# A change to a kernel

A Trainium2 kernel in Tile. Each change is traced through the code before it is run; then its result is given, and at the end why.

## The inputs

From the reference program:

~~~python
D_MODEL = 1024
BATCH = 1
SEQ = 512
DEPTH = 1
MIX_WIDTH = D_MODEL
GLA_HEADS = 4
GLA_DV = MIX_WIDTH // 2 // GLA_HEADS
GLA_DK = GLA_DV // 2
GLA_GATE_RANK = 16
GLA_GATE_NORM = 16.0
GLA_CHUNK = 64
SWA_HEAD_DIM = 64
SWA_Q_HEADS = MIX_WIDTH // 2 // SWA_HEAD_DIM
SWA_KV_HEADS = 2
SWA_BLOCK = 128
SWA_WINDOW = 128
REL_BUCKETS = 32
REL_MAX_DIST = 128
D_FF = 4 * D_MODEL
NORM_EPS = 1e-6
COL_SIZES = (
    GLA_HEADS * GLA_DK,
    GLA_HEADS * GLA_DK,
    GLA_HEADS * GLA_DV,
    GLA_HEADS * GLA_DV,
    2 * GLA_GATE_RANK,
    SWA_Q_HEADS * SWA_HEAD_DIM,
    SWA_KV_HEADS * SWA_HEAD_DIM,
    SWA_KV_HEADS * SWA_HEAD_DIM,
)
IN_COLS = int(sum(COL_SIZES))
SPLITS = [int(s) for s in np.cumsum(COL_SIZES)[:-1]]
DEPTH_2 = 2
HEAD_DIM = 64
Q_HEADS = 8
KV_HEADS = 2
GROUP = Q_HEADS // KV_HEADS
ATTN_WIDTH = Q_HEADS * HEAD_DIM
KV_WIDTH = KV_HEADS * HEAD_DIM
WINDOW = 128
BLOCK = 128
POOL_WIDTH = D_MODEL - ATTN_WIDTH
POOL_WINDOWS = (2, 4, 8, 16)
CONV_K = 31
def setup_inputs(seed=0):
    out = dict(first_inputs(seed))
    for name, value in second_inputs(seed + 1).items():
        if name != "x":
            out[name + "_2"] = value
    return out
def setup_inputs(seed=0):
    import zlib
    import numpy as np
    out = dict(_drawn_inputs(seed))
    spreads = {}
    factors = {'gla_norm': 2.888,
     'swa_sink': 64.0,
     'norm_mix_post': 2.937,
     'norm_mlp_pre': 10.244,
     'norm_mlp_post': 13.203,
     'a_sinks_2': 24.874,
     'c_dw_b_2': 15.511,
     'c_ln_b_2': 48.02,
     'pre_norm_2': 2.671,
     'post_norm_2': 11.351,
     'b_pool_scale_2': 3.141,
     'c_ln_g_2': 18.327}
    for name, (base, spread) in spreads.items():
        noise = np.random.default_rng([zlib.crc32(name.encode()), seed]).standard_normal(out[name].shape)
        drawn = base * np.exp(spread * noise) if base else spread * noise
        out[name] = __import__('jax').numpy.asarray(drawn.astype(out[name].dtype))
    for name, factor in factors.items():
        out[name] = (out[name] * factor).astype(out[name].dtype)
    return out
~~~

## The kernel

This version passes the check below. Parts that the changes do not touch are left out, as marked.

~~~python
from contextlib import ExitStack
import concourse.bass as bass
import concourse.tile as tile
from concourse import mybir
from concourse._compat import with_exitstack
F32 = mybir.dt.float32
F32R = mybir.dt.float32r
U32 = mybir.dt.uint32
AF = mybir.ActivationFunctionType
ALU = mybir.AluOpType
AX = mybir.AxisListType
PSUM = bass.MemoryType.PSUM
DRAM = bass.MemoryType.DRAM
T = 512
D = 1024
EPS = 1e-6
PARTS = ((0, 256), (256, 256))
POOL_CONV = (0, 3)
C_IDENT, C_MF, C_MB, C_EDGE, C_SCAN = 0, 128, 256, 384, 448
C_CONST = 960
C_ALIBI = 2048
PSUM_BANKS = {"acc": 2, "s": 2, "tp": 2, "o": 1, "m": 1}
class Net:
    def __init__(self, ctx, tc):
        self.tc, self.nc = tc, tc.nc
        p = lambda name, bufs, **kw: ctx.enter_context(tc.tile_pool(name=name, bufs=bufs, **kw))
        self.const = p("const", 1)
        self.big = p("big", 13)
        self.wp = p("wp", 3)
        self.whp = p("whp", 4)
        self.tp = p("tp", 17)
        self.small = p("small", 4)
        self.dram = p("dram", 1, space=DRAM)
        self.psp = {t: p("ps_" + t, n, space=PSUM) for t, n in PSUM_BANKS.items()}
    def b8(self, dt=F32, name="b8"):
        return self.big.tile([128, 4, T], dt, tag="b8", name=name)
    def t2(self, shape=(128, T), dt=F32, name="t2"):
        return self.tp.tile(list(shape), dt, tag="t2", name=name)
    def ps(self, tag, shape=(128, T), name=None):
        return self.psp[tag].tile(list(shape), F32, tag=tag, name=name or "ps_" + tag)
    def xbuf(self):
        return Act([self.b8(F32R, "xh0"), self.b8(F32R, "xh1")], [self.b8(F32R, "xl0"), self.b8(F32R, "xl1")])
    def split_into(self, hi, lo, src):
        nc = self.nc
        nc.scalar.activation(out=hi, in_=src, func=AF.Copy)
        nc.vector.tensor_tensor(out=lo, in0=src, in1=hi.bitcast(F32), op=ALU.subtract)
    def unit(self, loads, width=256, paired=False):
        nc = self.nc
        with self.tc.high_priority():
            raw = self.wp.tile([128, 4, width], F32, tag="w", name="w")
            for dst, src in loads(raw):
                nc.sync.dma_start(out=dst, in_=src)
            hi = self.whp.tile([128, 4, width], F32R, tag="wh", name="wh")
            lo = self.whp.tile([128, 4, width], F32R, tag="wl", name="wl")
            if paired:
                split = lambda t, f: [t.rearrange(f, v=2, j=2)[:, :, :, i, :] for i in range(2)]
                rv = split(raw, "p k (v j d) -> p k v j d")
                hv, lv = (split(t, "p k (j v d) -> p k v j d") for t in (hi, lo))
            else:
                rv, hv, lv = [raw], [hi], [lo]
            for r, h, l in zip(rv, hv, lv):
                nc.scalar.activation(out=h, in_=r, func=AF.Copy)
                nc.vector.tensor_tensor(out=l, in0=r, in1=h.bitcast(F32), op=ALU.subtract)
        return hi, lo
    def slab(self, w, c0, r0=0, width=256, rows="n", cols="n"):
        us = []
        for kh in range(2):
            a = r0 + kh * 512
            def loads(raw, kh=kh, a=a):
                if rows == f"m{kh}":
                    for kv in range(2):
                        yield raw[kv * 64:(kv + 1) * 64], w[
                            a + kv * 256:a + (kv + 1) * 256, c0:c0 + width
                        ].rearrange("(j d) c -> d j c", d=64)
                elif cols == "p":
                    for kv in range(2):
                        yield raw[:, :, kv * 128:(kv + 1) * 128], w[
                            a:a + 512, c0 + kv * 256:c0 + kv * 256 + 128
                        ].rearrange("(k p) c -> p k c", p=128)
                else:
                    yield raw, w[a:a + 512, c0:c0 + width].rearrange("(k p) c -> p k c", p=128)
            us.append(self.unit(loads, width, cols == "p"))
        return us
    def fm(self, us, i, x, t0=0, nt=T, width=128):
        nc = self.nc
        ps = self.ps("acc", [width, nt])
        n = 0
        for k in range(8):
            hi, lo = us[k // 4]
            xh, xl = x.hi(k, t0, nt), x.lo(k, t0, nt)
            for a, b in ((hi, xh), (hi, xl), (lo, xh)):
                nc.tensor.matmul(out=ps, lhsT=a[:, k % 4, i * width:(i + 1) * width], rhs=b, start=n == 0, stop=n == 23)
                n += 1
        return ps
    def tm(self, us, x, tb, width=256):
        nc = self.nc
        ps = self.ps("acc", [128, width])
        n = 0
        for k in range(8):
            hi, lo = us[k // 4]
            xh, xl = x.hi(k, tb * 128, 128), x.lo(k, tb * 128, 128)
            for a, b in ((xh, hi), (xh, lo), (xl, hi)):
                nc.tensor.matmul(out=ps, lhsT=a, rhs=b[:, k % 4, :], start=n == 0, stop=n == 23)
                n += 1
        return ps
class Act:
    def __init__(self, h, l):
        self.h, self.l = h, l
    def hi(self, k, t0=0, nt=T):
        return self.h[k // 4][:, k % 4, t0:t0 + nt]
    def lo(self, k, t0=0, nt=T):
        return self.l[k // 4][:, k % 4, t0:t0 + nt]
class Norm:
    def __init__(self, net, eng=None):
        self.net, self.acc, self.seen = net, net.t2(name="nacc"), set()
        self.eng = eng or net.nc.vector
    def add(self, src, t0, nt):
        net, nc = self.net, self.net.nc
        acc = self.acc[:, t0:t0 + nt]
        first = [p for p in PARTS if t0 <= p[0] < t0 + nt and p not in self.seen]
        self.seen.update(first)
        if first:
            nc.scalar.activation(out=acc, in_=src, func=AF.Square)
        else:
            sq = net.t2([128, nt], name="sq")
            nc.scalar.activation(out=sq, in_=src, func=AF.Square)
            self.eng.tensor_tensor(out=acc, in0=acc, in1=sq, op=ALU.add)
    def finish(self, t0, nt):
        st = colsum(self.net, self.acc[:, t0:t0 + nt], nt)
        return spread(self.net, rsqrt_cols(self.net, st, nt // 128, 1.0 / D), nt)
def colsum(net, src, nt):
    nc = net.nc
    n = nt // 128
    st = net.ps("m", [128, n], name="st")
    for i in range(n):
        nc.tensor.matmul(out=st[:, i:i + 1], lhsT=src[:, i * 128:(i + 1) * 128], rhs=net.ones[:, 0:1],
                         start=True, stop=True)
    return st
def rsqrt_cols(net, src, n, scale):
    nc = net.nc
    r = net.small.tile([128, n], F32, tag=f"r{n}", name="r")
    nc.scalar.activation(out=r, in_=src, func=AF.Sqrt, scale=scale, bias=net.eps[:, 0:1])
    nc.vector.reciprocal(out=r, in_=r)
    return r
def spread(net, r, nt):
    nc = net.nc
    rb = net.ps("tp", [128, nt], name="rb")
    for i in range(nt // 128):
        nc.tensor.matmul(out=rb[:, i * 128:(i + 1) * 128], lhsT=r[:, i:i + 1].to_broadcast([128, 128]),
                         rhs=net.ident, start=True, stop=True)
    return rb
def attention(net, q, kt, v, bias, sink, nsink, span, done):
    nc = net.nc
    def scores(n, kv):
# ... lines 155 to 158 left out
        nm, den, es = (net.small.tile([128, 4], F32, tag=t, name=t) for t in ("nm", "den", "es"))
# ... lines 160 to 174 left out
        return ls, den, es, kb0, w
    def sums(n, kv, o, st):
        ls, den, es, kb0, w = st
        r = slice(kv * 64, kv * 64 + 64)
# ... lines 179 to 194 left out
    st = scores(*units[0])
    yield
    o = None
    for i, (n, kv) in enumerate(units):
# ... lines 199 to 205 left out
        yield
        st = nxt
def weave(main, side, per):
    due = 0.0
    for step in main:
        step()
        due += per
        while due >= 1.0:
            next(side, None)
            due -= 1.0
    for _ in side:
        pass
@with_exitstack
def net_kernel(ctx: ExitStack, tc: tile.TileContext, a, consts, onehot, out):
    nc = tc.nc
    net = Net(ctx, tc)
    const, small = net.const, net.small
    sync, pool = nc.sync, nc.gpsimd
    al = slice(0, 128)
    cs = const.tile([128, C_CONST], F32, name="cs")
    x_t = [net.b8(name="x_t"), net.b8(name="x_t")]
    x_d = a["x"][0]
    xv = [x_t[tb // 2].rearrange("p a t -> p (a t)")[:, (tb % 2) * D:(tb % 2 + 1) * D] for tb in range(4)]
    names = [("norm_mix_pre", a["norm_mix_pre"][0:1, :]), ("norm_mix_post", a["norm_mix_post"][0:1, :]),
# ... lines 230 to 232 left out
             ("ln_g", a["c_ln_g_2"][0:1, :]), ("ln_b", a["c_ln_b_2"][0:1, :])]
    rows0 = net.t2([8, 128], name="rows0")
    nc.scalar.dma_start(out=cs[:, C_IDENT:C_IDENT + 128], in_=consts[:, C_IDENT:C_IDENT + 128])
    nc.scalar.dma_start(out=rows0, in_=names[0][1].rearrange("o (k p) -> (o k) p", p=128))
    for tb in range(4):
        sync.dma_start(out=xv[tb], in_=x_d[tb * 128:(tb + 1) * 128, :])
    net.ident = cs[:, C_IDENT:C_IDENT + 128]
# ... lines 240 to 243 left out
    net.ones = const.tile([128, 2], F32, name="ones")
    nc.vector.memset(net.ones, 1.0)
    net.eps = const.tile([128, 1], F32, name="eps")
    nc.vector.memset(net.eps, EPS)
    vec = const.tile([128, 96], F32, name="vec")
# ... lines 249 to 255 left out
    ss = const.tile([128, 4], F32, name="ss")
    X = net.xbuf()
    xp = [net.ps(t, name="xT") for t in ("acc", "acc", "s", "s", "tp", "tp", "o", "m")]
    for tb in range(4):
# ... lines 260 to 262 left out
        gk = g("norm_mix_pre", k)
# ... lines 264 to 266 left out
    for tb in range(4):
        sq = net.big.tile([128, D], F32, tag="b8", name="sqx")
        nc.scalar.activation(out=sq, in_=xv[tb], func=AF.Square, accum_out=ss[:, tb:tb + 1])
    r0 = const.tile([128, 4], F32, name="r0")
# ... lines 271 to 274 left out
    nc.scalar.activation(out=rb, in_=rbp, func=AF.Copy)
    w_in = a["w_in"][0]
    us_kv = net.slab(w_in, 2080)
    rows = net.t2([88, 128], name="rows")
    pool.dma_start(out=cs[:, 128:C_CONST], in_=consts[:, 128:C_CONST])
    for i, (nm, ap) in enumerate(names[1:]):
# ... lines 281 to 287 left out
    rel = const.tile([33, 8], F32, name="rel")
# ... lines 289 to 294 left out
    line = net.t2([8, 512], name="line")
    nc.vector.tensor_copy(out=line, in_=lps)
    line_d = net.dram.tile([8, 512], F32, name="line_d")
    pool.dma_start(out=line_d, in_=line)
    bias_t = const.tile([128, 8 * 384], F32, name="bias_t")
    bias = [bias_t[:, kv * 1536:(kv + 1) * 1536].rearrange("p (j s) -> p j s", j=4) for kv in range(2)]
# ... lines 301 to 303 left out
    def sinks(ap, nm):
        s = const.tile([128, 8], F32, name=nm)
        pool.dma_start(out=s, in_=ap.to_broadcast([128, 8]))
        ns = const.tile([128, 8], F32, name=nm + "n")
        nc.vector.tensor_scalar(out=ns, in0=s, scalar1=-1.0, scalar2=None, op0=ALU.mult)
        return s, ns
    sink1, nsink1 = sinks(a["swa_sink"][0:1, :], "sk1")
    gnorm = const.tile([128, 128], F32, name="gnorm")
    pool.dma_start(out=gnorm, in_=a["gla_norm"][0:1, :].to_broadcast([128, 128]))
    taps = const.tile([128, 8, 32], F32, name="taps")
# ... lines 314 to 316 left out
    pool.dma_start(out=wg[16:32, :, 64:128], in_=a["w_gate_up_bwd"][0].rearrange("r (h d) -> r h d", h=4))
    def scaled(dst, ps, t0=0, nt=T, scale=None, mul=None):
        m = (mul if mul is not None else rb)[:, t0:t0 + nt]
        if scale is None:
            nc.vector.tensor_tensor(out=dst, in0=ps, in1=m, op=ALU.mult)
        else:
            nc.vector.scalar_tensor_tensor(out=dst, in0=ps, scalar=scale, in1=m, op0=ALU.mult, op1=ALU.mult)
    def v_tok(vt):
        vps = net.ps("tp", [128, 4, 128], name="vps")
        for tb in range(4):
            nc.tensor.transpose(vps[:, tb, :], vt[:, tb * 128:(tb + 1) * 128], net.ident)
        v = net.t2([128, 4, 128], name="vs")
        nc.scalar.activation(out=v, in_=vps, func=AF.Copy)
        return v
# ... lines 331 to 336 left out
        us = net.slab(w_in, 1568 + sl * 128, cols="p")
# ... lines 338 to 342 left out
    M = net.xbuf()
    def done1(n, o):
        tt = slice(n * 128, n * 128 + 128)
        o = o[:, :, ::-1]
        nc.scalar.activation(out=M.h[1][:, :, tt], in_=o, func=AF.Copy)
        nc.vector.tensor_tensor(out=M.l[1][:, :, tt], in0=o, in1=M.h[1][:, :, tt].bitcast(F32), op=ALU.subtract)
    q_g, k_g, b_g = net.b8(name="q_g"), net.b8(name="k_g"), net.b8(name="b_g")
    dec = const.tile([128, 4, 8], F32, name="dec")
    def gates():
        zu = []
        with tc.high_priority():
            zraw = net.wp.tile([128, 8, 32], F32, tag="w", name="zraw")
            sync.dma_start(out=zraw, in_=w_in[:, 1536:1568].rearrange("(k p) c -> p k c", p=128))
            zh = net.whp.tile([128, 8, 32], F32R, tag="wh", name="zh")
            zl = net.whp.tile([128, 8, 32], F32R, tag="wl", name="zl")
            net.split_into(zh, zl, zraw)
        zu = [(zh[:, 0:4], zl[:, 0:4]), (zh[:, 4:8], zl[:, 4:8])]
        z = net.t2([32, T], name="z")
        nc.vector.tensor_tensor(out=z, in0=net.fm(zu, 0, X, width=32), in1=rb[0:32, :], op=ALU.mult)
        es = []
        for h in range(4):
            gp = net.ps("m", name="gp")
            nc.tensor.matmul(out=gp, lhsT=wg[:, h, :], rhs=z, start=True, stop=True)
            e = net.t2(name="e")
            nc.scalar.activation(out=e, in_=gp, func=AF.Abs, bias=gateb(h))
            nc.vector.tensor_scalar(out=b_g[:, h, :], in0=gp, scalar1=gateb(h), scalar2=0.0, op0=ALU.add, op1=ALU.min)
            es.append(e)
        for e in es:
            nc.scalar.activation(out=e, in_=e, func=AF.Exp, scale=-1.0)
        for e in es:
            nc.scalar.activation(out=e, in_=e, func=AF.Ln, bias=1.0)
        for h in range(4):
            b = b_g[:, h, :]
            nc.vector.tensor_tensor(out=es[h], in0=b, in1=es[h], op=ALU.subtract)
            for rr, st_ in ((slice(0, 64), 1), (slice(64, 128), -1)):
                nc.vector.tensor_tensor_scan(out=b[rr, ::st_], data0=scan_m[rr], data1=es[h][rr, ::st_], initial=0.0,
                                             op0=ALU.mult, op1=ALU.add)
    def qk(c0, dst, scale):
        us = []
        def block(j):
            if not us:
                us.extend(net.slab(w_in, c0))
            ps = net.fm(us, j, X)
            t = net.t2(name="qk")
            scaled(t, ps, scale=scale)
            for i in range(2):
                for o in range(2):
                    nc.scalar.activation(out=dst[o * 64:o * 64 + 64, 2 * j + i, :], in_=t[i * 64:i * 64 + 64, :],
                                         func=AF.Copy)
# ... lines 392 to 394 left out
    va = net.b8(name="va")
    ga = net.b8(name="ga")
    o_g = net.b8(name="o_g")
    oss = const.tile([128, 16], F32, name="oss")
    am = [net.t2([128, 4, 128], name=f"am{d}") for d in range(2)]
    Sh = [net.t2([128, 4, 128], name=f"S{i}") for i in range(2)]
    S = lambda rr, c: Sh[c // 4][rr, c % 4, :]
    for t in am + Sh:
        pool.memset(t, 0.0)
    chunks = lambda t: t.rearrange("p (c t) -> p c t", c=8)
    def gla():
        hs = {}
        def decays(h):
# ... lines 408 to 470 left out
        for h in range(4):
# ... lines 472 to 477 left out
            yield
    def tok(c0, dst, eng):
        us = []
        def block(tb):
            if not us:
                us.extend(net.slab(w_in, c0))
            ps = net.tm(us, X, tb)
            nc.scalar.activation(out=dst(tb), in_=ps, func=AF.Copy, scale=r0[:, tb:tb + 1])
        return [lambda tb=tb: block(tb) for tb in range(4)]
    cols = lambda t, i: lambda tb: t[:, tb, i * 256:(i + 1) * 256]
    side = gla()
    for step in tok(512, cols(va, 0), 0):
        step()
    weave(tok(768, cols(va, 1), 0) + tok(1024, cols(ga, 0), 0) + tok(1280, cols(ga, 1), 0), side, 1.1)
    for tb in range(4):
# ... lines 493 to 499 left out
        for tb in range(4):
# ... lines 501 to 505 left out
    H = [net.b8(name="h"), net.b8(name="h")]
    class Post:
        def __init__(self, gpost, gpre, resid=None, scaled=False):
            self.gpost, self.gpre, self.resid, self.scaled = gpost, gpre, resid, scaled
            self.y = [net.b8(name="y"), net.b8(name="y")]
            self.norm = self.n2 = self.X = self.rb = None
        def yb(self, k, t0, nt):
            return self.y[k // 4][:, k % 4, t0:t0 + nt]
        def sq(self, src, t0, nt):
            if self.norm is None:
                self.norm = Norm(net)
            self.norm.add(src, t0, nt)
        def take(self, k, ps, t0, nt):
            nc.scalar.activation(out=self.yb(k, t0, nt), in_=ps, func=AF.Copy)
            self.sq(ps, t0, nt)
        def finish(self, t0, nt):
            if self.X is None:
                self.X = net.xbuf()
                self.n2 = Norm(net)
                if not self.scaled:
                    self.rb = net.t2(name="rbs")
            rb = self.norm.finish(t0, nt)
            X = self.X
            for k in range(8):
                y, h = self.yb(k, t0, nt), H[k // 4][:, k % 4, t0:t0 + nt]
                gk = g(self.gpre, k)
                nc.vector.scalar_tensor_tensor(out=y, in0=y, scalar=g(self.gpost, k), in1=rb, op0=ALU.mult, op1=ALU.mult)
                if self.resid:
                    nc.vector.tensor_tensor(out=h, in0=y, in1=self.resid(k, t0, nt), op=ALU.add)
                else:
                    pool.tensor_tensor(out=h, in0=y, in1=h, op=ALU.add)
                if not self.scaled:
                    hi = X.hi(k, t0, nt)
                    nc.scalar.activation(out=hi, in_=h, func=AF.Copy, scale=gk)
                    nc.vector.scalar_tensor_tensor(out=X.lo(k, t0, nt), in0=h, scalar=gk, in1=hi.bitcast(F32),
                                                   op0=ALU.mult, op1=ALU.subtract)
                self.n2.add(h, t0, nt)
            rb2 = self.n2.finish(t0, nt)
            if not self.scaled:
                nc.scalar.activation(out=self.rb[:, t0:t0 + nt], in_=rb2, func=AF.Copy)
                return
            for k in range(8):
                u = net.t2([128, nt], name="u")
                nc.vector.scalar_tensor_tensor(out=u, in0=H[k // 4][:, k % 4, t0:t0 + nt], scalar=g(self.gpre, k),
                                               in1=rb2, op0=ALU.mult, op1=ALU.mult)
                net.split_into(X.hi(k, t0, nt), X.lo(k, t0, nt), u)
    def out_gemm(slabs, x, post, order):
        us = {}
        left = {p: 8 for p in PARTS}
        for k, part in order:
            if k // 2 not in us:
                us[k // 2] = slabs(k // 2)
            t0, nt = part or (0, T)
            post.take(k, net.fm(us[k // 2], k % 2, x, t0, nt), t0, nt)
            for p in [part] if part else PARTS:
                left[p] -= 1
                if not left[p]:
                    post.finish(*p)
    A, B = PARTS
    LATE = [(k, None) for k in range(4)] + [(k, p) for p in PARTS for k in range(4, 8)]
    BOTH = [(k, p) for h in range(2) for p in PARTS for k in range(h * 4, h * 4 + 4)]
    def blocks(slab_of, order, x, sink, split):
        us = {}
        def get(s):
            if s not in us:
                us[s] = slab_of(s)
            return us[s]
        for t0, nt in PARTS:
            for s, i, tag in order[:split]:
                sink(tag, net.fm(get(s), i, x, t0, nt), t0, nt)
        for s, i, tag in order[split:]:
            sink(tag, net.fm(get(s), i, x), 0, T)
    def resid0(k, t0, nt):
        nb = nt // 128
        xk = net.t2([128, nb, 128], name="xk")
        sync.dma_start(out=xk, in_=x_d[t0:t0 + nt, k * 128:(k + 1) * 128].rearrange("(b p) c -> p b c", p=128))
        ps = net.ps("s", [128, nt], name="xT2")
        for i in range(nb):
            nc.tensor.transpose(ps[:, i * 128:(i + 1) * 128], xk[:, i, :], net.ident)
        return ps
    w_out = a["w_out"][0]
    post = Post("norm_mix_post", "norm_mlp_pre", resid0)
    out_gemm(lambda s: net.slab(w_out, s * 256, rows="m1"), M, post, BOTH)
    X, rb = post.X, post.rb
    w_up, w_down = a["w_up"][0], a["w_down"][0]
    post = Post("norm_mlp_post", "pre0")
    for gi in range(4):
        F = net.xbuf()
        def relu2(k, ps, t0, nt):
            v_ = net.t2([128, nt], name="v_")
            nc.vector.scalar_tensor_tensor(out=v_, in0=ps, scalar=0.0, in1=rb[:, t0:t0 + nt], op0=ALU.max, op1=ALU.mult)
            nc.scalar.activation(out=F.hi(k, t0, nt), in_=v_, func=AF.Square)
            pool.tensor_tensor(out=v_, in0=v_, in1=v_, op=ALU.mult)
            nc.vector.tensor_tensor(out=F.lo(k, t0, nt), in0=v_, in1=F.hi(k, t0, nt).bitcast(F32), op=ALU.subtract)
# ... lines 600 to 613 left out
            def take(k, ps, t0, nt):
                y = post.yb(k, t0, nt)
                nc.vector.tensor_tensor(out=y, in0=y, in1=ps, op=ALU.add)
                post.sq(y, t0, nt)
            post.take = take
            out_gemm(lambda s: net.slab(w_down, s * 256, r0=gi * 1024), F, post, LATE)
    X, rb = post.X, post.rb
# ... lines 621 to 629 left out
    def put_a(tag, ps, t0, nt):
        if tag[0] == "g":
            sg = sga[:, tag[1], t0:t0 + nt]
            scaled(sg, ps, t0, nt)
            nc.scalar.activation(out=sg, in_=sg, func=AF.Silu)
        elif tag[0] == "q":
            scaled(q[:, tag[1], t0:t0 + nt], ps, t0, nt, scale=0.125)
        else:
            scaled({"k": kt, "v": vt}[tag[0]][:, t0:t0 + nt], ps, t0, nt)
    def slab_a(s):
        return net.slab(wa, (768, 896, 512, 0, 128)[s], cols="n" if s == 2 else "p")
# ... lines 641 to 645 left out
    M = net.xbuf()
    def done2(n, o):
        tt = slice(n * 128, n * 128 + 128)
        y = net.t2([128, 4, 128], name="ya")
        nc.vector.tensor_tensor(out=y, in0=o, in1=sga[:, :, tt], op=ALU.mult)
        nc.scalar.activation(out=M.h[0][:, :, tt], in_=y, func=AF.Copy)
        nc.vector.tensor_tensor(out=M.l[0][:, :, tt], in0=y, in1=M.h[0][:, :, tt].bitcast(F32), op=ALU.subtract)
# ... lines 653 to 659 left out
        for lv in range(gq + 1):
# ... lines 661 to 667 left out
    def gb_block(us, gq):
        if not us:
            us.extend(net.slab(wa, 1792 + (gq // 2) * 256))
        scaled(sgb[:, gq, :], net.fm(us, gq % 2, X))
# ... lines 672 to 684 left out
    wo = a["ab_w_out_2"][0]
    post = Post("post0", "pre1", scaled=True)
    out_gemm(lambda s: net.slab(wo, s * 256, rows="m0"), M, post, LATE)
    X = post.X
    wc = a["c_w_in_2"][0]
    for hf in range(2):
        tr = net.t2([31, T], name="taps_r")
# ... lines 692 to 696 left out
    cf = [net.b8(name="cf"), net.b8(name="cf")]
    gl = [net.b8(name="gl"), net.b8(name="gl")]
    blk = lambda t, k: t[k // 4][:, k % 4, :]
    def conv(k):
        gk, ck = blk(gl, k), blk(cf, k)
        tap = lambda s: taps[:, k, 30 - s:31 - s]
        if k in POOL_CONV:
            nc.scalar.activation(out=ck, in_=gk, func=AF.Identity, scale=tap(0), bias=g("dw_b", k))
            for s in range(1, 31):
                pr = net.t2(name="pr")
                nc.scalar.activation(out=pr[:, s:T], in_=gk[:, 0:T - s], func=AF.Copy, scale=tap(s))
                pool.tensor_tensor(out=ck[:, s:T], in0=ck[:, s:T], in1=pr[:, s:T], op=ALU.add)
            return
        cp = net.ps("s", name="cp")
        nc.vector.tensor_scalar(out=cp, in0=gk, scalar1=tap(0), scalar2=g("dw_b", k), op0=ALU.mult, op1=ALU.add)
        for s in range(1, 31):
            nc.vector.scalar_tensor_tensor(out=cp[:, s:T], in0=gk[:, 0:T - s], scalar=tap(s), in1=cp[:, s:T],
                                           op0=ALU.mult, op1=ALU.add)
        nc.scalar.activation(out=ck, in_=cp, func=AF.Copy)
    for kp in range(4):
        usa = net.slab(wc, kp * 256)
        usb = net.slab(wc, 1024 + kp * 256)
        for i in range(2):
            k = kp * 2 + i
            pb = net.fm(usb, i, X)
            pa = net.fm(usa, i, X)
            with tc.high_priority():
                nc.scalar.activation(out=blk(gl, k), in_=pb, func=AF.Sigmoid)
                nc.vector.tensor_tensor(out=blk(gl, k), in0=pa, in1=blk(gl, k), op=ALU.mult)
            conv(k)
    sgt = [net.b8(name="sgt"), net.b8(name="sgt")]
    for s in range(4):
        us = net.slab(wc, 2048 + s * 256)
        for i in range(2):
            k = s * 2 + i
            ps = net.fm(us, i, X)
            with tc.high_priority():
                nc.scalar.activation(out=blk(sgt, k), in_=ps, func=AF.Silu)
    asum = net.t2(name="asum")
    nc.vector.tensor_tensor(out=asum, in0=blk(cf, 0), in1=blk(cf, 1), op=ALU.add)
    for k in range(2, 8):
        nc.vector.tensor_tensor(out=asum, in0=asum, in1=blk(cf, k), op=ALU.add)
    st = colsum(net, asum, T)
    mu = small.tile([128, 4], F32, tag="mu", name="mu")
    nc.vector.tensor_scalar(out=mu, in0=st, scalar1=1.0 / D, scalar2=None, op0=ALU.mult)
    mub = spread(net, mu, T)
    nv = Norm(net)
    for k in range(8):
        ck = blk(cf, k)
        nc.vector.tensor_tensor(out=ck, in0=ck, in1=mub, op=ALU.subtract)
        nv.add(ck, 0, T)
    rbv = nv.finish(0, T)
    Y = net.xbuf()
    for k in range(8):
        ck = blk(cf, k)
        nc.vector.scalar_tensor_tensor(out=ck, in0=ck, scalar=g("ln_g", k), in1=rbv, op0=ALU.mult, op1=ALU.mult)
        nc.scalar.activation(out=ck, in_=ck, func=AF.Silu, bias=g("ln_b", k))
        nc.vector.tensor_tensor(out=ck, in0=ck, in1=blk(sgt, k), op=ALU.mult)
        net.split_into(Y.hi(k), Y.lo(k), ck)
    gpost = net.big.tile([128, D], F32, tag="b8", name="gpost")
    sync.dma_start(out=gpost, in_=a["post_norm_2"][1:2, :].to_broadcast([128, D]))
    wl = a["c_w_out_2"][0]
    yt = [net.b8(name="yt"), net.b8(name="yt")]
    ytv = lambda tb: yt[tb // 2].rearrange("p a t -> p (a t)")[:, (tb % 2) * D:(tb % 2 + 1) * D]
    ssq = const.tile([128, 4, 4], F32, name="ssq")
    def part_o(us, s, tb):
        ps = net.tm(us, Y, tb)
        nc.vector.tensor_copy(out=ytv(tb)[:, s * 256:(s + 1) * 256], in_=ps)
        sq = net.t2([128, 256], name="sq")
        nc.scalar.activation(out=sq, in_=ps, func=AF.Square, accum_out=ssq[:, tb, s:s + 1])
    for s in range(3):
        us = net.slab(wl, s * 256)
        for tb in range(4):
            part_o(us, s, tb)
    us = net.slab(wl, 768)
    for tb in range(4):
        hT = [net.ps(t, name="hT") for t in ("s", "tp")]
# ... lines 774 to 776 left out
        part_o(us, 3, tb)
        st = small.tile([128, 1], F32, tag="st1", name="st1")
        nc.vector.tensor_reduce(out=st, in_=ssq[:, tb, :], axis=AX.X, op=ALU.add)
        r = rsqrt_cols(net, st, 1, 1.0 / D)
        for hf in range(2):
            yv = ytv(tb)[:, hf * T:(hf + 1) * T]
            nc.vector.scalar_tensor_tensor(out=yv, in0=yv, scalar=r[:, 0:1], in1=gpost[:, hf * T:(hf + 1) * T],
# ... lines 784 to 786 left out
_INS = [
# ... lines 788 to 798 left out
    same = (p[:, None] // 64) == (p[None, :] // 64)
# ... lines 800 to 811 left out
    nb, me = 16, 8
# ... lines 813 to 821 left out
def kernel(**inputs):
# ... lines 823 to 829 left out
    def put(name, arr):
        arr = _np.ascontiguousarray(arr)
        arrays[f"in_{name}_dram"] = arr
        return nc.dram_tensor(f"in_{name}_dram", arr.shape, _mybir.dt.from_np(arr.dtype), kind="ExternalInput").ap()
# ... lines 834 to 836 left out
    consts, onehot = put("shape_constants", c), put("shape_onehot", oh)
    out = nc.dram_tensor("out_0_dram", (1, T, D), _mybir.dt.float32, kind="ExternalOutput").ap()
# ... lines 839 to 843 left out
~~~

## The check

Each version is built for the chip and then run in the instruction-level simulator with its race detector on. The run must end, and the outputs must be finite and agree with the reference within bounds. A version can fail by a data race, a semaphore race, a deadlock, NaN or inf, wrong values, a read of memory that it has not written, or a refusal by the build. The simulator fills memory that was never written with NaN and refuses most reads of bytes that still belong to an earlier tile. Tile gives a tile its slot at its first write; tiles of one tag take their slots in the order in which the code first writes them, while other ready work may be reordered; a deadlock over slots is found when the kernel is built.

## Change 1, to the kernel above

~~~diff
--- before.py
+++ after.py
@@ -1,4 +1,4 @@
-from contextlib import ExitStack
+from contextlib import ExitStack, nullcontext
 import concourse.bass as bass
 import concourse.tile as tile
 from concourse import mybir
@@ -15,7 +15,8 @@
 D = 1024
 EPS = 1e-6
 PARTS = ((0, 256), (256, 256))
-POOL_CONV = (0, 3)
+POOL_CONV = (0, 2, 4)
+PRIO = 1000
 C_IDENT, C_MF, C_MB, C_EDGE, C_SCAN = 0, 128, 256, 384, 448
 C_CONST = 960
 C_ALIBI = 2048
@@ -29,6 +30,7 @@
         self.wp = p("wp", 3)
         self.whp = p("whp", 4)
         self.tp = p("tp", 17)
+        self.sqp = p("sqp", 2)
         self.small = p("small", 4)
         self.dram = p("dram", 1, space=DRAM)
         self.psp = {t: p("ps_" + t, n, space=PSUM) for t, n in PSUM_BANKS.items()}
@@ -44,25 +46,30 @@
         nc = self.nc
         nc.scalar.activation(out=hi, in_=src, func=AF.Copy)
         nc.vector.tensor_tensor(out=lo, in0=src, in1=hi.bitcast(F32), op=ALU.subtract)
-    def unit(self, loads, width=256, paired=False):
+    def unit(self, loads, width=256, paired=False, dst=None, lo_eng=None, prio=PRIO):
         nc = self.nc
-        with self.tc.high_priority():
+        ctx = self.tc.high_priority(prio) if prio else nullcontext()
+        with ctx:
             raw = self.wp.tile([128, 4, width], F32, tag="w", name="w")
-            for dst, src in loads(raw):
-                nc.sync.dma_start(out=dst, in_=src)
-            hi = self.whp.tile([128, 4, width], F32R, tag="wh", name="wh")
-            lo = self.whp.tile([128, 4, width], F32R, tag="wl", name="wl")
-            if paired:
-                split = lambda t, f: [t.rearrange(f, v=2, j=2)[:, :, :, i, :] for i in range(2)]
-                rv = split(raw, "p k (v j d) -> p k v j d")
-                hv, lv = (split(t, "p k (j v d) -> p k v j d") for t in (hi, lo))
-            else:
-                rv, hv, lv = [raw], [hi], [lo]
-            for r, h, l in zip(rv, hv, lv):
-                nc.scalar.activation(out=h, in_=r, func=AF.Copy)
-                nc.vector.tensor_tensor(out=l, in0=r, in1=h.bitcast(F32), op=ALU.subtract)
-        return hi, lo
-    def slab(self, w, c0, r0=0, width=256, rows="n", cols="n"):
+            for d, src in loads(raw):
+                nc.sync.dma_start(out=d, in_=src)
+            if dst is None:
+                dst = [(self.whp.tile([128, 4, width], F32R, tag="wh", name="wh"),
+                        self.whp.tile([128, 4, width], F32R, tag="wl", name="wl"))]
+            n = 4 // len(dst)
+            for d, (hi, lo) in enumerate(dst):
+                rw = raw[:, d * n:(d + 1) * n]
+                if paired:
+                    split = lambda t, f: [t.rearrange(f, v=2, j=2)[:, :, :, i, :] for i in range(2)]
+                    rv = split(rw, "p k (v j d) -> p k v j d")
+                    hv, lv = (split(t, "p k (j v d) -> p k v j d") for t in (hi, lo))
+                else:
+                    rv, hv, lv = [rw], [hi], [lo]
+                for r, h, l in zip(rv, hv, lv):
+                    nc.scalar.activation(out=h, in_=r, func=AF.Copy)
+                    (lo_eng or nc.vector).tensor_tensor(out=l, in0=r, in1=h.bitcast(F32), op=ALU.subtract)
+        return [(hi[:, k, :], lo[:, k, :]) for hi, lo in dst for k in range(n)]
+    def slab(self, w, c0, r0=0, width=256, rows="n", cols="n", dst=(None, None), lo_eng=(None, None), prio=PRIO):
         us = []
         for kh in range(2):
             a = r0 + kh * 512
@@ -79,28 +86,26 @@
                         ].rearrange("(k p) c -> p k c", p=128)
                 else:
                     yield raw, w[a:a + 512, c0:c0 + width].rearrange("(k p) c -> p k c", p=128)
-            us.append(self.unit(loads, width, cols == "p"))
+            us += self.unit(loads, width, cols == "p", dst[kh], lo_eng[kh], prio)
         return us
     def fm(self, us, i, x, t0=0, nt=T, width=128):
         nc = self.nc
         ps = self.ps("acc", [width, nt])
         n = 0
-        for k in range(8):
-            hi, lo = us[k // 4]
+        for k, (hi, lo) in enumerate(us):
             xh, xl = x.hi(k, t0, nt), x.lo(k, t0, nt)
             for a, b in ((hi, xh), (hi, xl), (lo, xh)):
-                nc.tensor.matmul(out=ps, lhsT=a[:, k % 4, i * width:(i + 1) * width], rhs=b, start=n == 0, stop=n == 23)
+                nc.tensor.matmul(out=ps, lhsT=a[:, i * width:(i + 1) * width], rhs=b, start=n == 0, stop=n == 23)
                 n += 1
         return ps
     def tm(self, us, x, tb, width=256):
         nc = self.nc
         ps = self.ps("acc", [128, width])
         n = 0
-        for k in range(8):
-            hi, lo = us[k // 4]
+        for k, (hi, lo) in enumerate(us):
             xh, xl = x.hi(k, tb * 128, 128), x.lo(k, tb * 128, 128)
             for a, b in ((xh, hi), (xh, lo), (xl, hi)):
-                nc.tensor.matmul(out=ps, lhsT=a, rhs=b[:, k % 4, :], start=n == 0, stop=n == 23)
+                nc.tensor.matmul(out=ps, lhsT=a, rhs=b, start=n == 0, stop=n == 23)
                 n += 1
         return ps
 class Act:
@@ -122,7 +127,7 @@
         if first:
             nc.scalar.activation(out=acc, in_=src, func=AF.Square)
         else:
-            sq = net.t2([128, nt], name="sq")
+            sq = net.sqp.tile([128, nt], F32, tag="sq", name="sq")
             nc.scalar.activation(out=sq, in_=src, func=AF.Square)
             self.eng.tensor_tensor(out=acc, in0=acc, in1=sq, op=ALU.add)
     def finish(self, t0, nt):
@@ -205,6 +210,20 @@
             done(n, o.rearrange("p (j q) -> p j q", j=4))
         yield
         st = nxt
+class Side:
+    def __init__(self):
+        self.q = []
+    def add(self, gen):
+        self.q.append(gen)
+    def step(self, n=1):
+        while n > 0 and self.q:
+            try:
+                next(self.q[0])
+                n -= 1
+            except StopIteration:
+                self.q.pop(0)
+    def drain(self):
+        self.step(1 << 30)
 def weave(main, side, per):
     due = 0.0
     for step in main:
@@ -232,8 +251,8 @@
              ("post0", a["post_norm_2"][0:1, :]), ("dw_b", a["c_dw_b_2"][0:1, :]),
              ("ln_g", a["c_ln_g_2"][0:1, :]), ("ln_b", a["c_ln_b_2"][0:1, :])]
     rows0 = net.t2([8, 128], name="rows0")
-    nc.scalar.dma_start(out=cs[:, C_IDENT:C_IDENT + 128], in_=consts[:, C_IDENT:C_IDENT + 128])
-    nc.scalar.dma_start(out=rows0, in_=names[0][1].rearrange("o (k p) -> (o k) p", p=128))
+    sync.dma_start(out=cs[:, C_IDENT:C_IDENT + 128], in_=consts[:, C_IDENT:C_IDENT + 128])
+    sync.dma_start(out=rows0, in_=names[0][1].rearrange("o (k p) -> (o k) p", p=128))
     for tb in range(4):
         sync.dma_start(out=xv[tb], in_=x_d[tb * 128:(tb + 1) * 128, :])
     net.ident = cs[:, C_IDENT:C_IDENT + 128]
@@ -274,7 +293,7 @@
     rb = net.t2(name="rb0")
     nc.scalar.activation(out=rb, in_=rbp, func=AF.Copy)
     w_in = a["w_in"][0]
-    us_kv = net.slab(w_in, 2080)
+    us_kv = net.slab(w_in, 2080, prio=0)
     rows = net.t2([88, 128], name="rows")
     pool.dma_start(out=cs[:, 128:C_CONST], in_=consts[:, 128:C_CONST])
     for i, (nm, ap) in enumerate(names[1:]):
@@ -349,14 +368,13 @@
     q_g, k_g, b_g = net.b8(name="q_g"), net.b8(name="k_g"), net.b8(name="b_g")
     dec = const.tile([128, 4, 8], F32, name="dec")
     def gates():
-        zu = []
-        with tc.high_priority():
+        with tc.high_priority(PRIO):
             zraw = net.wp.tile([128, 8, 32], F32, tag="w", name="zraw")
             sync.dma_start(out=zraw, in_=w_in[:, 1536:1568].rearrange("(k p) c -> p k c", p=128))
             zh = net.whp.tile([128, 8, 32], F32R, tag="wh", name="zh")
             zl = net.whp.tile([128, 8, 32], F32R, tag="wl", name="zl")
             net.split_into(zh, zl, zraw)
-        zu = [(zh[:, 0:4], zl[:, 0:4]), (zh[:, 4:8], zl[:, 4:8])]
+        zu = [(zh[:, k, :], zl[:, k, :]) for k in range(8)]
         z = net.t2([32, T], name="z")
         nc.vector.tensor_tensor(out=z, in0=net.fm(zu, 0, X, width=32), in1=rb[0:32, :], op=ALU.mult)
         es = []
@@ -485,10 +503,10 @@
             nc.scalar.activation(out=dst(tb), in_=ps, func=AF.Copy, scale=r0[:, tb:tb + 1])
         return [lambda tb=tb: block(tb) for tb in range(4)]
     cols = lambda t, i: lambda tb: t[:, tb, i * 256:(i + 1) * 256]
-    side = gla()
+    gla_side = gla()
     for step in tok(512, cols(va, 0), 0):
         step()
-    weave(tok(768, cols(va, 1), 0) + tok(1024, cols(ga, 0), 0) + tok(1280, cols(ga, 1), 0), side, 1.1)
+    weave(tok(768, cols(va, 1), 0) + tok(1024, cols(ga, 0), 0) + tok(1280, cols(ga, 1), 0), gla_side, 1.1)
     for tb in range(4):
         gt = ga[:, tb, :]
         nc.scalar.activation(out=gt, in_=gt, func=AF.Silu)
@@ -505,8 +523,8 @@
         net.split_into(M.hi(h), M.lo(h), tp)
     H = [net.b8(name="h"), net.b8(name="h")]
     class Post:
-        def __init__(self, gpost, gpre, resid=None, scaled=False):
-            self.gpost, self.gpre, self.resid, self.scaled = gpost, gpre, resid, scaled
+        def __init__(self, gpost, gpre, scaled=False):
+            self.gpost, self.gpre, self.scaled = gpost, gpre, scaled
             self.y = [net.b8(name="y"), net.b8(name="y")]
             self.norm = self.n2 = self.X = self.rb = None
         def yb(self, k, t0, nt):
@@ -526,30 +544,32 @@
                     self.rb = net.t2(name="rbs")
             rb = self.norm.finish(t0, nt)
             X = self.X
+            yield
             for k in range(8):
                 y, h = self.yb(k, t0, nt), H[k // 4][:, k % 4, t0:t0 + nt]
                 gk = g(self.gpre, k)
                 nc.vector.scalar_tensor_tensor(out=y, in0=y, scalar=g(self.gpost, k), in1=rb, op0=ALU.mult, op1=ALU.mult)
-                if self.resid:
-                    nc.vector.tensor_tensor(out=h, in0=y, in1=self.resid(k, t0, nt), op=ALU.add)
-                else:
-                    pool.tensor_tensor(out=h, in0=y, in1=h, op=ALU.add)
+                pool.tensor_tensor(out=h, in0=y, in1=h, op=ALU.add)
                 if not self.scaled:
                     hi = X.hi(k, t0, nt)
                     nc.scalar.activation(out=hi, in_=h, func=AF.Copy, scale=gk)
                     nc.vector.scalar_tensor_tensor(out=X.lo(k, t0, nt), in0=h, scalar=gk, in1=hi.bitcast(F32),
                                                    op0=ALU.mult, op1=ALU.subtract)
                 self.n2.add(h, t0, nt)
+                yield
             rb2 = self.n2.finish(t0, nt)
             if not self.scaled:
                 nc.scalar.activation(out=self.rb[:, t0:t0 + nt], in_=rb2, func=AF.Copy)
                 return
+            yield
             for k in range(8):
                 u = net.t2([128, nt], name="u")
                 nc.vector.scalar_tensor_tensor(out=u, in0=H[k // 4][:, k % 4, t0:t0 + nt], scalar=g(self.gpre, k),
                                                in1=rb2, op0=ALU.mult, op1=ALU.mult)
                 net.split_into(X.hi(k, t0, nt), X.lo(k, t0, nt), u)
-    def out_gemm(slabs, x, post, order):
+                yield
+    side = Side()
+    def out_gemm(slabs, x, post, order, per=3):
         us = {}
         left = {p: 8 for p in PARTS}
         for k, part in order:
@@ -560,31 +580,38 @@
             for p in [part] if part else PARTS:
                 left[p] -= 1
                 if not left[p]:
-                    post.finish(*p)
+                    side.drain()
+                    side.add(post.finish(*p))
+                    side.step()
+            side.step(per)
     A, B = PARTS
     LATE = [(k, None) for k in range(4)] + [(k, p) for p in PARTS for k in range(4, 8)]
     BOTH = [(k, p) for h in range(2) for p in PARTS for k in range(h * 4, h * 4 + 4)]
-    def blocks(slab_of, order, x, sink, split):
+    def blocks(slab_of, order, x, sink, split, per=3):
         us = {}
         def get(s):
             if s not in us:
                 us[s] = slab_of(s)
             return us[s]
-        for t0, nt in PARTS:
+        for t0, nt in PARTS if split else ():
             for s, i, tag in order[:split]:
                 sink(tag, net.fm(get(s), i, x, t0, nt), t0, nt)
+                side.step(per)
+            side.drain()
         for s, i, tag in order[split:]:
             sink(tag, net.fm(get(s), i, x), 0, T)
-    def resid0(k, t0, nt):
-        nb = nt // 128
-        xk = net.t2([128, nb, 128], name="xk")
-        sync.dma_start(out=xk, in_=x_d[t0:t0 + nt, k * 128:(k + 1) * 128].rearrange("(b p) c -> p b c", p=128))
-        ps = net.ps("s", [128, nt], name="xT2")
-        for i in range(nb):
-            nc.tensor.transpose(ps[:, i * 128:(i + 1) * 128], xk[:, i, :], net.ident)
-        return ps
+    def residual():
+        for k in range(8):
+            xk = net.t2([128, 4, 128], name="xk")
+            sync.dma_start(out=xk, in_=x_d[:, k * 128:(k + 1) * 128].rearrange("(b p) c -> p b c", p=128))
+            ps = net.ps("s", name="xT2")
+            for tb in range(4):
+                nc.tensor.transpose(ps[:, tb * 128:(tb + 1) * 128], xk[:, tb, :], net.ident)
+            nc.scalar.activation(out=H[k // 4][:, k % 4, :], in_=ps, func=AF.Copy)
+            yield
+    side.add(residual())
     w_out = a["w_out"][0]
-    post = Post("norm_mix_post", "norm_mlp_pre", resid0)
+    post = Post("norm_mix_post", "norm_mlp_pre")
     out_gemm(lambda s: net.slab(w_out, s * 256, rows="m1"), M, post, BOTH)
     X, rb = post.X, post.rb
     w_up, w_down = a["w_up"][0], a["w_down"][0]
@@ -684,9 +711,10 @@
         net.split_into(M.h[1][:, gq, :], M.l[1][:, gq, :], sg)
     wo = a["ab_w_out_2"][0]
     post = Post("post0", "pre1", scaled=True)
-    out_gemm(lambda s: net.slab(wo, s * 256, rows="m0"), M, post, LATE)
+    out_gemm(lambda s: net.slab(wo, s * 256, rows="m0"), M, post, LATE, 5)
     X = post.X
     wc = a["c_w_in_2"][0]
+    LO = [(None, pool)] * 12
     for hf in range(2):
         tr = net.t2([31, T], name="taps_r")
         sync.dma_start(out=tr, in_=a["c_dw_w_2"][0, :, 0, hf * T:(hf + 1) * T])
@@ -708,79 +736,107 @@
                 pool.tensor_tensor(out=ck[:, s:T], in0=ck[:, s:T], in1=pr[:, s:T], op=ALU.add)
             return
         cp = net.ps("s", name="cp")
-        nc.vector.tensor_scalar(out=cp, in0=gk, scalar1=tap(0), scalar2=g("dw_b", k), op0=ALU.mult, op1=ALU.add)
-        for s in range(1, 31):
+        nc.vector.tensor_scalar(out=cp[:, 1:T], in0=gk[:, 0:T - 1], scalar1=tap(1), scalar2=g("dw_b", k), op0=ALU.mult,
+                                op1=ALU.add)
+        nc.vector.tensor_copy(out=cp[:, 0:1], in_=g("dw_b", k))
+        for s in range(2, 31):
             nc.vector.scalar_tensor_tensor(out=cp[:, s:T], in0=gk[:, 0:T - s], scalar=tap(s), in1=cp[:, s:T],
                                            op0=ALU.mult, op1=ALU.add)
-        nc.scalar.activation(out=ck, in_=cp, func=AF.Copy)
+        nc.vector.scalar_tensor_tensor(out=ck, in0=gk, scalar=tap(0), in1=cp, op0=ALU.mult, op1=ALU.add)
+    mean_w = const.tile([128, 128], F32, name="mean_w")
+    nc.vector.memset(mean_w, 1.0 / D)
+    def glu(usa, usb, i, k, parts):
+        for t0, nt in parts:
+            dst = blk(gl, k)[:, t0:t0 + nt]
+            pb = net.fm(usb, i, X, t0, nt)
+            pa = net.fm(usa, i, X, t0, nt)
+            with tc.high_priority(PRIO):
+                nc.scalar.activation(out=dst, in_=pb, func=AF.Sigmoid)
+                nc.vector.tensor_tensor(out=dst, in0=pa, in1=dst, op=ALU.mult)
+            side.step(5)
+    mub = None
     for kp in range(4):
-        usa = net.slab(wc, kp * 256)
-        usb = net.slab(wc, 1024 + kp * 256)
+        usb = net.slab(wc, 1024 + kp * 256, lo_eng=LO[kp * 2])
+        usa = net.slab(wc, kp * 256, lo_eng=LO[kp * 2 + 1])
+        if kp == 0:
+            for p in PARTS:
+                for i in range(2):
+                    glu(usa, usb, i, i, [p])
+                side.drain()
         for i in range(2):
             k = kp * 2 + i
-            pb = net.fm(usb, i, X)
-            pa = net.fm(usa, i, X)
-            with tc.high_priority():
-                nc.scalar.activation(out=blk(gl, k), in_=pb, func=AF.Sigmoid)
-                nc.vector.tensor_tensor(out=blk(gl, k), in0=pa, in1=blk(gl, k), op=ALU.mult)
+            if kp:
+                glu(usa, usb, i, k, [(0, T)])
             conv(k)
     sgt = [net.b8(name="sgt"), net.b8(name="sgt")]
     for s in range(4):
-        us = net.slab(wc, 2048 + s * 256)
+        us = net.slab(wc, 2048 + s * 256, lo_eng=LO[8 + s])
         for i in range(2):
             k = s * 2 + i
             ps = net.fm(us, i, X)
-            with tc.high_priority():
+            with tc.high_priority(PRIO):
                 nc.scalar.activation(out=blk(sgt, k), in_=ps, func=AF.Silu)
-    asum = net.t2(name="asum")
-    nc.vector.tensor_tensor(out=asum, in0=blk(cf, 0), in1=blk(cf, 1), op=ALU.add)
-    for k in range(2, 8):
-        nc.vector.tensor_tensor(out=asum, in0=asum, in1=blk(cf, k), op=ALU.add)
-    st = colsum(net, asum, T)
-    mu = small.tile([128, 4], F32, tag="mu", name="mu")
-    nc.vector.tensor_scalar(out=mu, in0=st, scalar1=1.0 / D, scalar2=None, op0=ALU.mult)
-    mub = spread(net, mu, T)
-    nv = Norm(net)
-    for k in range(8):
-        ck = blk(cf, k)
-        nc.vector.tensor_tensor(out=ck, in0=ck, in1=mub, op=ALU.subtract)
-        nv.add(ck, 0, T)
-    rbv = nv.finish(0, T)
+    wl = a["c_w_out_2"][0]
+    ws = []
+    for s in range(4):
+        if s < 2:
+            dst = (None, None)
+        elif s == 2:
+            hl = [net.big.tile([128, 8, 256], F32R, tag="b8", name="w8") for _ in range(2)]
+            dst = [[(hl[0][:, kh * 4:kh * 4 + 4], hl[1][:, kh * 4:kh * 4 + 4])] for kh in range(2)]
+        else:
+            dst = [[tuple(net.t2([128, 2, 256], F32R, name="w2") for _ in range(2)) for _ in range(2)] for _ in range(2)]
+        ws.append(net.slab(wl, s * 256, dst=dst, prio=0))
+    gpost = [net.t2(name="gpost") for _ in range(2)]
+    for hf in range(2):
+        sync.dma_start(out=gpost[hf], in_=a["post_norm_2"][1:2, hf * T:(hf + 1) * T].to_broadcast([128, T]))
+    mub = net.ps("m", name="mub")
+    order = [k for k in range(8) if k not in POOL_CONV] + list(POOL_CONV)
+    for n, k in enumerate(range(8)):
+        nc.tensor.matmul(out=mub, lhsT=mean_w, rhs=blk(cf, k), start=n == 0, stop=n == 7)
     Y = net.xbuf()
-    for k in range(8):
-        ck = blk(cf, k)
-        nc.vector.scalar_tensor_tensor(out=ck, in0=ck, scalar=g("ln_g", k), in1=rbv, op0=ALU.mult, op1=ALU.mult)
-        nc.scalar.activation(out=ck, in_=ck, func=AF.Silu, bias=g("ln_b", k))
-        nc.vector.tensor_tensor(out=ck, in0=ck, in1=blk(sgt, k), op=ALU.mult)
-        net.split_into(Y.hi(k), Y.lo(k), ck)
-    gpost = net.big.tile([128, D], F32, tag="b8", name="gpost")
-    sync.dma_start(out=gpost, in_=a["post_norm_2"][1:2, :].to_broadcast([128, D]))
-    wl = a["c_w_out_2"][0]
+    nv = Norm(net, pool)
+    def layer_norm(t0, nt):
+        tt = slice(t0, t0 + nt)
+        for k in range(8):
+            ck = blk(cf, k)[:, tt]
+            nc.vector.tensor_tensor(out=ck, in0=ck, in1=mub[:, tt], op=ALU.subtract)
+            nv.add(ck, t0, nt)
+            yield
+        rbv = nv.finish(t0, nt)
+        yield
+        for k in range(8):
+            ck = blk(cf, k)[:, tt]
+            nc.vector.scalar_tensor_tensor(out=ck, in0=ck, scalar=g("ln_g", k), in1=rbv, op0=ALU.mult, op1=ALU.mult)
+            nc.scalar.activation(out=ck, in_=ck, func=AF.Silu, bias=g("ln_b", k))
+            pool.tensor_tensor(out=ck, in0=ck, in1=blk(sgt, k)[:, tt], op=ALU.mult)
+            net.split_into(Y.hi(k, t0, nt), Y.lo(k, t0, nt), ck)
+            yield
     yt = [net.b8(name="yt"), net.b8(name="yt")]
     ytv = lambda tb: yt[tb // 2].rearrange("p a t -> p (a t)")[:, (tb % 2) * D:(tb % 2 + 1) * D]
     ssq = const.tile([128, 4, 4], F32, name="ssq")
-    def part_o(us, s, tb):
-        ps = net.tm(us, Y, tb)
-        nc.vector.tensor_copy(out=ytv(tb)[:, s * 256:(s + 1) * 256], in_=ps)
-        sq = net.t2([128, 256], name="sq")
-        nc.scalar.activation(out=sq, in_=ps, func=AF.Square, accum_out=ssq[:, tb, s:s + 1])
-    for s in range(3):
-        us = net.slab(wl, s * 256)
-        for tb in range(4):
-            part_o(us, s, tb)
-    us = net.slab(wl, 768)
+    side.add(layer_norm(*PARTS[0]))
+    side.drain()
+    side.add(layer_norm(*PARTS[1]))
     for tb in range(4):
+        if tb == 2:
+            side.drain()
+        for s in range(4):
+            ps = net.tm(ws[s], Y, tb)
+            nc.vector.tensor_copy(out=ytv(tb)[:, s * 256:(s + 1) * 256], in_=ps)
+            sq = net.sqp.tile([128, 256], F32, tag="sq", name="sq")
+            nc.scalar.activation(out=sq, in_=ps, func=AF.Square, accum_out=ssq[:, tb, s:s + 1])
+            side.step(3)
         hT = [net.ps(t, name="hT") for t in ("s", "tp")]
         for k in range(8):
             nc.tensor.transpose(hT[k // 4][:, (k % 4) * 128:(k % 4 + 1) * 128],
                                 H[k // 4][:, k % 4, tb * 128:(tb + 1) * 128], net.ident)
-        part_o(us, 3, tb)
         st = small.tile([128, 1], F32, tag="st1", name="st1")
         nc.vector.tensor_reduce(out=st, in_=ssq[:, tb, :], axis=AX.X, op=ALU.add)
         r = rsqrt_cols(net, st, 1, 1.0 / D)
         for hf in range(2):
             yv = ytv(tb)[:, hf * T:(hf + 1) * T]
-            nc.vector.scalar_tensor_tensor(out=yv, in0=yv, scalar=r[:, 0:1], in1=gpost[:, hf * T:(hf + 1) * T],
+            nc.vector.scalar_tensor_tensor(out=yv, in0=yv, scalar=r[:, 0:1], in1=gpost[hf],
                                            op0=ALU.mult, op1=ALU.mult)
             nc.vector.tensor_tensor(out=yv, in0=yv, in1=hT[hf], op=ALU.add)
             sync.dma_start(out=out[0, tb * 128:(tb + 1) * 128, hf * T:(hf + 1) * T], in_=yv)
~~~

### Trace

1. The diff in order, without judgement.
- Imports gain `nullcontext`; `POOL_CONV` becomes (0, 2, 4); `PRIO` is added; new pool `sqp`, 2 slots, tag "sq".
- `unit`/`slab` take `dst`, `lo_eng` and `prio`, and return (hi, lo) pairs of [128, width], four from a `unit` and eight from a `slab`; `fm`/`tm` enumerate them.
- `Norm.add` draws `sq` from `sqp`. `Side` queues generators.
- Early DMAs move to sync; `us_kv` uses `prio=0`; `gates` builds eight pairs.
- `Post.finish` becomes a generator; `resid0` becomes `residual()`, filling `H`.
- `out_gemm` and `blocks` step and drain `side`.
- The conv starts from tap 1 and ends with tap 0. `glu` runs kp 0 in two halves.
- The tail gets preloaded weights `ws`, `mean_w`, `mub` in bank "m", and a two-half `layer_norm`.

2. Pair indexing. By default `dst` has one pair, n = 4, so `unit` yields k = 0..3 and two units give eight; `us[0]` is row block 0, `us[7]` block 7. For s = 3, `dst[kh]` has two pairs, n = 2, raw slices 0:2 and 2:4, again eight. For s = 2, `hl[0][:, kh * 4:kh * 4 + 4]` covers 0:4 and 4:8. `n` in `fm` still counts 0..23 with stop at 23. The `gates` pairs are [128, 32] and `i` is 0, so the slice is 0:32. Shapes agree.

3. Is anything in `X` read before the generator writes it? In the third `out_gemm`, LATE runs k 0..3 whole, then A k 4..7. At A's last block `side.drain()`, `side.add`, `side.step()` run A's first piece, setting `self.X`, `self.n2` and, if unscaled, `self.rb`. At B's last block `side.drain()` completes A before B is queued. Then `glu` for `PARTS[0]` reads columns 0:256, and `side.drain()` stands before `PARTS[1]`. `blocks` with a split does likewise: A, drain, B. Which split each hidden call passes is left out; the printed function drains whenever split is non-zero.

4. Who writes `H` before `pool.tensor_tensor(out=h, in0=y, in1=h, op=ALU.add)`? `residual()` is queued before the first `out_gemm`; with per = 3 its eight pieces finish by the third block, and the drain at A's end would cover any remainder. `H` is written through ScalarE from PSUM bank "s" and read by GpSimd in SBUF, so no GpSimd operand lies in PSUM. The removed VectorE add was the one with a PSUM input. This closes.

5. New GpSimd uses: `lo_eng` subtract (raw, hi, lo), the `Norm` add with `pool` (acc, sq) and the product with `sgt` are SBUF only. The Trainium skill's PSUM page bars GpSimd from PSUM; `mub` and `rbv` are read only on VectorE, one PSUM tensor input each.

6. Convolution. `cp[:, 1:T]` gets tap 1 plus bias; `cp[:, 0:1]` gets the bias through `tensor_copy`, so column 0 is written before the last read. Trip s = 2 adds on columns 2:T, s = 30 on 30:T, and the end forms `gk*tap(0) + cp` over all columns. That equals the old sum with the order altered. `cp` takes fp32, as the PSUM page asks.

7. Mean: `mean_w` holds 1/1024 in all 128x128 places; eight matmuls, start at n = 0 and stop at n = 7, sum all 1024 channels and put the mean on every partition. `order` is unused, which costs nothing. Centred values, squares and the rsqrt with scale 1/D follow as before.

8. Suspicion: bank "m" has one slot, and `mub` holds it while `nv.finish` of half A asks for `st` from the same tag. Release of `mub` needs half B's eight subtractions, traced later. Do those depend on `st`? Each is `ck - mub[:, 256:512]` in place on columns 256:512 of cf; half A touches only 0:256. Their other predecessors are the mean matmuls, with what those wait for, and half A's subtractions, which read the same bank; none of these needs `st`. They need no new tile, and half B's `sq` allocation comes after the subtraction. So they can be ordered ahead of A's column sum, since other ready work may be reordered. `mub` then frees and `st` gets its slot. No cycle.

9. "tp" has two slots: `rbv` A, `rbv` B, and `hT`. Half B needs 8 + 1 + 8 pieces. tb 0 steps 12, so `rbv` B is traced before the first `hT`, which takes the slot of `rbv` A. tb 1 finishes the remaining readers by its second s, before its own `hT`. No reader is stranded.

10. Tag b8, 13 slots, at the tail: H 2, cf 2, sgt 2, w8 2, Y 4 make 12, and `yt[0]` is the thirteenth. `yt[1]` is first written at tb = 2, after `side.drain()`, when every cf and sgt reader has been traced and none needs `yt[1]`. Earlier, w8 meets H 2, cf 2, gl 2, X 4, sgt 2, which is 12; the second w8 tile waits for gl or X, whose readers are older. During the first `out_gemm`: M 4, y 2, H 2, X 4 make 12.

11. Other slots: "wh" and "wl" have four each; s = 0 and 1 hold exactly four, and nothing asks later. t2 holds eight w2, two gpost and one nacc: 11 of 17. `sq` in `Norm.add` is read at once, and the order of its tag follows the code.

12. Space in bytes per partition. b8 13*8192 = 106496; w 12288; wh and wl 32768; t2 34816; sq 2*2048 = 4096; together 190464. Const tiles printed or inferred: cs 3840, bias_t 12288, taps 1024, gnorm 512, mean_w 512, vec 384 and small ones come to about 19100; small about 1000. That is near 210600 against roughly 212992 (208 KiB). Some allocations are left out, so the total stays open: tight, not shown to overflow.

13. `high_priority(PRIO)` takes an argument unseen before; its acceptance rests on the builder. `for t0, nt in PARTS if split else ()` parses as a conditional iterable. `side` is bound before its closures run, and the gla generator has its own name.

14. Weighing: no printed line gives a wrong value, an unwritten read or a cycle. The riskiest new access is `st` in bank "m" behind `mub`, closed by `nc.vector.tensor_tensor(out=ck, in0=ck, in1=mub[:, tt], op=ALU.subtract)` on half B being independent of it. The remaining risks are a build refusal over space and the builder failing to find that order. The forecast is a pass.

Verdict before the run: it passes the check (chance of passing: 69 in 100).

### Result

The version passed the check.

## Why change 1 passed

A near version deadlocked:

~~~text
DeadlockException: Deadlock detected!
Tile hT_8963 (needed by I-8965, InstMatmult from kernel.py::831) is waiting for a slot of tag 's' of pool 'ps_s' (bufs=2); all of that tag's slots are held by hT_8672, hT_8830.
Tile yt_8424 (needed by I-8531, InstTensorCopy from kernel.py::825) is waiting for a slot of tag 'b8' of pool 'big' (bufs=13); all of that tag's slots are held by cf_6980, cf_6981, gpost_8408, h_1922, h_1923, sgt_8096, sgt_8097, w8_8378, w8_8379, xh0_8419, xh1_8420, xl0_8421, xl1_8422.
Tile ps_acc_8584 (needed by I-8585, InstMatmult from kernel.py::108) is waiting for a slot of tag 'acc' of pool 'ps_acc' (bufs=2); all of that tag's slots are held by ps_acc_8506, ps_acc_8544.
[cut]
~~~

From that version to this one:

~~~diff
--- before.py
+++ after.py
@@ -788,6 +788,7 @@
             dst = [[tuple(net.t2([128, 2, 256], F32R, name="w2") for _ in range(2)) for _ in range(2)] for _ in range(2)]
         ws.append(net.slab(wl, s * 256, dst=dst, prio=0))
-    gpost = net.big.tile([128, D], F32, tag="b8", name="gpost")
-    sync.dma_start(out=gpost, in_=a["post_norm_2"][1:2, :].to_broadcast([128, D]))
+    gpost = [net.t2(name="gpost") for _ in range(2)]
+    for hf in range(2):
+        sync.dma_start(out=gpost[hf], in_=a["post_norm_2"][1:2, hf * T:(hf + 1) * T].to_broadcast([128, T]))
     mub = net.ps("m", name="mub")
     order = [k for k in range(8) if k not in POOL_CONV] + list(POOL_CONV)
@@ -836,5 +837,5 @@
         for hf in range(2):
             yv = ytv(tb)[:, hf * T:(hf + 1) * T]
-            nc.vector.scalar_tensor_tensor(out=yv, in0=yv, scalar=r[:, 0:1], in1=gpost[:, hf * T:(hf + 1) * T],
+            nc.vector.scalar_tensor_tensor(out=yv, in0=yv, scalar=r[:, 0:1], in1=gpost[hf],
                                            op0=ALU.mult, op1=ALU.mult)
             nc.vector.tensor_tensor(out=yv, in0=yv, in1=hT[hf], op=ALU.add)
~~~

The easiest place to break is tag `b8` in the tail, which has 13 slots. H, cf, sgt and `w8` take 2 each and Y takes 4, making 12, so `yt[0]` gets the thirteenth. `yt[1]` is first written at `tb == 2`, after `side.drain()`.

Half B of `layer_norm` is only stepped between the output blocks. It must read cf and sgt before their slots free, so `yt[0]` must not wait for them. The line that keeps this is `gpost = [net.t2(name="gpost") for _ in range(2)]`.

The near version took `gpost` from `b8`. Its message lists 13 holders, `gpost_8408` among them and no `yt`, so `yt_8424` is the fourteenth. The copy I-8531 waits, and `ps_acc_8506` and `ps_acc_8544` fill tag `acc`, so `ps_acc_8584` waits too.

The closing edge is likely tag `sq`; the message is cut before showing it. Half B's seventh piece is coded after the third block's `sq`, which reads the waiting `ps_acc`. Tiles of one tag are first written in code order, so half B stalls and cf and sgt stay held.

The deciding rule, slots given at first write in tag order, comes from the check's statement; the message shows the holders.

On a chip. No chip run of this version is shown, and a pass in the simulator leaves that open.

The trace in hindsight. The forecast was right. Step 10 decided it: 12 held tiles, `yt[0]` the thirteenth and `yt[1]` held back until the drain. Step 9's count of half B's pieces supports it.

Step 11 passed over `sq` quickly, although its order makes half B depend on the output blocks.

The result settles step 8's order around `mub`, the open space sum of step 12 and the argument to `high_priority` in step 13. Step 12 rested partly on left-out allocations, and step 3 on hidden split values. Step 8's chain is absent from the printed part of the near version's message.

To carry over. When a change preloads tiles in a pool and interleaves a generator with the loop that writes the output, count the tag's slots at the output's first write, and check that this write waits on no tile whose last reader is coded behind it in another tag's order.
